# A change to a kernel

A Trainium2 kernel in raw Bass. Each change is traced through the code before it is run; then its result is given, and at the end why.

## The inputs

From the reference program:

~~~python
D_MODEL = 1024
BATCH = 1
SEQ = 512
DEPTH = 2
DA_HEADS = 8
DA_HEAD_DIM = 64
DA_WIDTH = DA_HEADS * 2 * DA_HEAD_DIM
SSD_WIDTH = D_MODEL
SSD_HEAD_DIM = 64
SSD_HEADS = SSD_WIDTH // SSD_HEAD_DIM
SSD_GROUPS = 2
SSD_STATE = 128
SSD_CONV = 4
SSD_CHUNK = 128
SSD_CONV_DIM = SSD_WIDTH + 2 * SSD_GROUPS * SSD_STATE
SW_HEADS = 16
SW_KV_HEADS = 2
SW_GQ = SW_HEADS // SW_KV_HEADS
SW_HEAD_DIM = 64
SW_WIDTH = SW_HEADS * SW_HEAD_DIM
SW_KV_WIDTH = SW_KV_HEADS * SW_HEAD_DIM
WINDOW = 128
Q_BLOCK = 128
EPS = 1e-5
N_EVEN = (DEPTH + 1) // 2
N_ODD = DEPTH // 2
EVEN_IN = 4 * DA_WIDTH + SSD_WIDTH + SSD_CONV_DIM + SSD_HEADS
EVEN_SPLITS = [DA_WIDTH, 2 * DA_WIDTH, 3 * DA_WIDTH, 4 * DA_WIDTH,
               4 * DA_WIDTH + SSD_WIDTH, 4 * DA_WIDTH + SSD_WIDTH + SSD_CONV_DIM]
ODD_IN = 2 * SW_WIDTH + 2 * SW_KV_WIDTH
ODD_SPLITS = [SW_WIDTH, SW_WIDTH + SW_KV_WIDTH, SW_WIDTH + 2 * SW_KV_WIDTH]
DEPTH_2 = 1
HEAD_DIM = 64
SB_HEADS = 4
DSA_HEADS = 4
NSA_HEADS = 4
def setup_inputs(seed=0):
    out = dict(first_inputs(seed))
    for name, value in second_inputs(seed + 1).items():
        if name != "x":
            out[name + "_2"] = value
    return out
def setup_inputs(seed=0):
    import zlib
    import numpy as np
    out = dict(_drawn_inputs(seed))
    spreads = {}
    factors = {'conv_b_a': 2.788,
     'ssd_norm_a': 3.955,
     'lambda_q1_a': 8.0,
     'lambda_k1_a': 8.0,
     'lambda_k2_a': 2.8,
     'subln_a': 6.812,
     'norm_c': 7.126,
     'b_in_c': 4.336,
     'cmp_pos_k_2': 8.0,
     'cmp_pos_v_2': 3.475,
     'norm_mem_q_2': 8.0,
     'norm_mem_kv_2': 6.816,
     'sinks_c': 4.913,
     'norm_ffn_2': 8.0}
    for name, (base, spread) in spreads.items():
        noise = np.random.default_rng([zlib.crc32(name.encode()), seed]).standard_normal(out[name].shape)
        drawn = base * np.exp(spread * noise) if base else spread * noise
        out[name] = __import__('jax').numpy.asarray(drawn.astype(out[name].dtype))
    for name, factor in factors.items():
        out[name] = (out[name] * factor).astype(out[name].dtype)
    return out
~~~

## The kernel

This version passes the check below. Parts that the changes do not touch are left out, as marked.

~~~python
import math
from contextlib import ExitStack
import concourse.bass as bass
import numpy as np
from concourse import mybir
F32 = mybir.dt.float32
F32R = mybir.dt.float32r
ALU = mybir.AluOpType
ACT = mybir.ActivationFunctionType
AXX = mybir.AxisListType.X
P = 128
D = 1024
S = 512
NT = S // P
KD = D // P
# ... lines 16 to 23 left out
NFF = FF // P
N_CMP = 31
EPS_A = 1e-5
EPS_B = 1e-6
# ... lines 28 to 48 left out
for _n, _w in [("dt_bias", 16), ("a_log", 16), ("d_skip", 16), ("sinks", 16), ("lq1", 64), ("lk1", 64),
               ("lq2", 64), ("lk2", 64)]:
    ROWS[_n] = (_at, _w)
# ... lines 52 to 58 stand in the diff
for _n, _c in STAGES:
    START[_n] = _at
    _at += _c
N_UNITS = _at
def build(nc, w_dram, x_dram, mem_dram, const_dram, cols_dram, rows_dram, big_dram, out_dram):
    ctx = ExitStack()
    with ctx:
# ... lines 66 to 69 left out
        def at(name, shape, dtype, place):
            return nc.alloc_sbuf_tensor_at(name, shape, dtype, offset=base + 4 * place)
# ... lines 72 to 78 left out
        LINE = 512
# ... lines 80 to 82 left out
        H_PLACE, HL_PLACE = take(KD * S, LINE), take(KD * S, LINE)
        h_hi = at("h_hi", [P, KD, S], F32R, H_PLACE)
        h_lo = at("h_lo", [P, KD, S], F32R, HL_PLACE)
        ARENA = take(26624, LINE)
# ... lines 87 to 89 left out
        scr = sb("scr", [P, 4096], LINE)
# ... lines 91 to 96 left out
        ps = ctx.enter_context(nc.psum_tensor("ps", [P, 8, 512], F32))
# ... lines 98 to 111 left out
        def col(name, i=0, n=1):
            a = COLS[name][0] + i
            return cols[:, a:a + n]
# ... lines 115 to 117 left out
        def part(a, shape):
# ... lines 119 to 125 left out
        ident = const("ident")
        ss = small[:, 0:64]
        ms = small[:, 64:128]
        rs = small[:, 128:192]
        neg_half = small[:, 192:256]
# ... lines 131 to 136 left out
        weights_used = lasting_sem("weights_used")
# ... lines 138 to 148 left out
        last_read = {}
        def cut_high(act, u):
            act.wait_ge(raw_loaded[u % RAW], 16 * (u // RAW + 1))
            if u in last_read:
                act.wait_ge(*last_read[u])
            elif u - CUT >= first_unit[0]:
                act.wait_ge(weights_used, u - CUT + 1)
            act.activation(cut_hi[:, u % CUT, :], raw[:, u % RAW, :], ACT.Copy).then_inc(hi_ready, 1)
# ... lines 157 to 160 left out
        def unit(pe, u):
            pe.wait_ge(lo_ready, u + 1)
            return cut_hi[:, u % CUT, :], cut_lo[:, u % CUT, :]
        def product(pe, out, left, right, start, stop):
            a = pe.matmul(out, left[0], right[0], start=start, stop=False)
            pe.matmul(out, left[0], right[1], start=False, stop=False)
            return a, pe.matmul(out, left[1], right[0], start=False, stop=stop)
# ... lines 168 to 205 left out
        class Part:
            cuts = 0
# ... lines 208 to 211 left out
            def pe(self, pe):
                pass
            def act(self, act):
                pass
            def dve(self, dve):
                pass
            def pool(self, pool):
                pass
# ... lines 220 to 231 left out
            def act(self, act):
                act.dma_start(consts[:, 0:P], const_dram[:, 0:P]).then_inc(const_loaded, 16)
                act.dma_start(cols[:, :], cols_dram).then_inc(small_loaded, 16)
                act.dma_start(rows[:, :], rows_dram.partition_broadcast(P)).then_inc(small_loaded, 16)
            def pe(self, pe):
                pe.wait_ge(const_loaded, 16)
            def dve(self, dve):
                dve.memset(neg_half, -0.5).then_inc(setup_chain, 1)
            def pool(self, pool):
                pool.wait_ge(setup_chain, 1)
        class Lambda(Part):
            def act(self, act):
                act.wait_ge(lam_dots, 2)
                act.activation(small[:, 334:336], small[:, 332:334], ACT.Exp).then_inc(lam_exps, 1)
                act.activation(small[:, 336:352], row("a_log"), ACT.Exp).then_inc(lam_exps, 1)
                act.wait_ge(tables_loaded, 16)
# ... lines 248 to 264 left out
            def pe(self, pe):
                pe.wait_ge(tables_loaded, 16)
        class Norm(Part):
# ... lines 268 to 276 left out
            def act(self, act):
                for t in range(self.nt):
                    if self.ready:
                        act.wait_ge(*self.ready(t))
                    act.activation(self.xs[:, t, :], self.src[:, t, :], ACT.Square, scale=D ** -0.5,
                                   accum_out=ss[:, t:t + 1])\
# ... lines 283 to 289 left out
                for k in range(KD):
                    act.wait_ge(self.turned, k + 1)
                    act.activation(h_hi[:, k, 0:self.n_tok], ps[:, k, 0:self.n_tok], ACT.Copy,
                                   scale=col(self.gain, k)).then_inc(self.out_hi, 1)
            def add_eps(self, dve, t):
                dve.wait_ge(self.squared, t + 1)
                dve.tensor_scalar(ms[:, t:t + 1], ss[:, t:t + 1], self.eps, None, ALU.add).then_inc(self.mean, 1)
            def scale(self, dve, t):
                dve.wait_ge(self.rooted, t + 1)
                dve.tensor_scalar(self.xs[:, t, :], self.src[:, t, :], rs[:, t:t + 1], None, ALU.mult)\
                   .then_inc(self.scaled, 1)
# ... lines 301 to 305 left out
            def dve(self, dve):
# ... lines 307 to 318 left out
                for k in range(KD):
                    dve.wait_ge(self.out_hi, k + 1)
                    dve.scalar_tensor_tensor(h_lo[:, k, 0:self.n_tok], ps[:, k, 0:self.n_tok], col(self.gain, k),
                                             h_hi[:, k, 0:self.n_tok].bitcast(F32), ALU.mult, ALU.subtract)\
                       .then_inc(self.out_lo, 1)
            def pool(self, pool):
                for t in range(self.nt):
                    pool.wait_ge(self.mean, t + 1)
                    pool.tensor_tensor(rs[:, t:t + 1], ms[:, t:t + 1], neg_half[:, 0:1], ALU.pow)\
                        .then_inc(self.rooted, 1)
            def pe(self, pe):
                if self.after:
                    pe.wait_ge(*self.after.banks_read())
                for t in range(self.nt):
                    pe.wait_ge(self.scaled, t + 1)
                    for k in range(KD):
                        last = pe.transpose(ps[:, k, t * P:(t + 1) * P], self.xs[:, t, k * P:(k + 1) * P], ident)
                        if t == self.nt - 1:
                            last.then_inc(self.turned, 1)
        class Projection(Part):
            def __init__(self, tag, stage, jobs, outs, nt=NT, banks=(0, 1, 2, 3, 4, 5, 6, 7), norm=None, low="dve", beside=None):
                self.done, self.out_act, self.out_dve = sem(tag + "_done"), sem(tag + "_out_act"), sem(tag + "_out_dve")
                self.u0, self.jobs, self.outs, self.nt, self.banks = START[stage], jobs, outs, nt, banks
                self.n = self.cuts = dict(STAGES)[stage]
                self.pe_turns, self.span = KD * len(jobs), None
                self.starts = []
                for j, job in enumerate(jobs):
                    bk = KD if job[0] == "F" else job[2]
                    self.starts += range(KD * j, KD * (j + 1), bk)
                self.norm, self.low, self.beside = norm, low, beside
                self.widths, self.last_unit = [], []
                u = 0
                for job in jobs:
                    u += 1 if job[0] == "F" else KD // job[2]
                    for _ in range(1 if job[0] == "F" else nt):
                        self.widths.append(nt * P if job[0] == "F" else job[1])
                        self.last_unit.append(u - 1)
                assert u == self.n and len(self.widths) == len(outs), (tag, u, self.n)
            def bank(self, i, n):
                return ps[:, self.banks[i % len(self.banks)], 0:n]
            def all_read(self, pe):
                for who, done in (("act", self.out_act), ("dve", self.out_dve)):
                    n = sum(o[0] == who for o in self.outs)
                    if n:
                        pe.wait_ge(done, n)
            def emptied(self, pe, i):
                n_banks = len(self.banks)
                j = max((j for j in range(i) if self.banks[j % n_banks] == self.banks[i % n_banks]), default=-1)
                if j >= 0:
                    who = self.outs[j][0]
                    n = sum(o[0] == who for o in self.outs[:j + 1])
                    pe.wait_ge(self.out_act if who == "act" else self.out_dve, n)
            def pe(self, pe):
                u, i, n_tok = self.u0, 0, self.nt * P
                for job in self.jobs:
                    if job[0] == "F":
                        self.emptied(pe, i)
                        w = unit(pe, u)
                        for k in range(KD):
# ... lines 378 to 381 left out
                            if k == 0 and u:
                                a.then_inc(weights_used, 1)
                            if k < KD - 1:
                                yield
                        z.then_inc(self.done, 1)
# ... lines 387 to 393 left out
                    for k in range(KD):
                        if k % bk == 0:
                            w = unit(pe, u)
                        for t in range(self.nt):
                            a, z = product(pe, self.bank(i + t, n),
                                           (h_hi[:, k, t * P:(t + 1) * P], h_lo[:, k, t * P:(t + 1) * P]),
                                           [v[:, (k % bk) * n:(k % bk + 1) * n] for v in w], k == 0, k == KD - 1)
                            if k % bk == 0 and t == 0 and u:
                                a.then_inc(weights_used, 1)
                            if k == KD - 1:
                                z.then_inc(self.done, 1)
                        if k % bk == bk - 1:
                            u += 1
                        yield
                    i += self.nt
            def act(self, act):
                for f in range(self.n + 1):
                    if f < self.n:
                        cut_high(act, self.u0 + f + 1)
                    for i, (who, what, dst, arg) in enumerate(self.outs):
                        if who != "act" or self.last_unit[i] != f - 1:
                            continue
                        act.wait_ge(self.done, i + 1)
                        bank = self.bank(i, self.widths[i])
                        if what == "copy":
                            act.activation(dst, bank, ACT.Copy, scale=arg).then_inc(self.out_act, 1)
                        elif what == "silu":
                            act.activation(dst, bank, ACT.Silu).then_inc(self.out_act, 1)
                        elif what == "tanh":
                            act.activation(dst, bank, ACT.Tanh, scale=arg).then_inc(self.out_act, 1)
                    if self.beside:
                        self.beside.later_act(act, f)
                    yield
            def dve(self, dve):
                for f in range(self.n + 1):
                    if self.low == "dve" and f < self.n:
                        cut_low(dve, self.u0 + f + 1)
                    for i, (who, what, dst, arg) in enumerate(self.outs):
                        if who != "dve" or self.last_unit[i] != f - 1:
                            continue
                        dve.wait_ge(self.done, i + 1)
# ... lines 435 to 454 left out
            def pool(self, pool):
                if self.low == "pool":
                    for f in range(1, self.n + 1):
                        cut_low(pool, self.u0 + f)
# ... lines 459 to 467 left out
            def act(self, act):
                for k in range(1, self.nk):
                    cut_high(act, self.u0 + k)
# ... lines 471 to 513 left out
            def pe(self, pe):
                for k in range(self.nk):
                    for t in range(NT):
                        last = pe.transpose(ps[:, k, t * P:(t + 1) * P], self.src(t, k), ident)
                    last.then_inc(self.turned, 1)
# ... lines 519 to 545 left out
            def pool(self, pool):
                for k in range(self.nk if self.gate else 0):
                    pool.wait_ge(self.out_hi, k + 1)
                    pool.tensor_tensor(self.dst(k)[1], self.gate(k), self.dst(k)[0].bitcast(F32),
                                       ALU.subtract).then_inc(self.out_lo, 1)
# ... lines 551 to 556 left out
            def pe(self, pe):
                if self.by_dve is None:
                    self.projection.all_read(pe)
                else:
                    pe.wait_ge(self.projection.out_dve, self.by_dve)
# ... lines 562 to 564 left out
            def pe(self, pe):
                pe.wait_ge(*self.attention.outputs)
        def attend(tag, units, maps=1, fill=None, squares=None, lead=None):
# ... lines 568 to 578 left out
            def pe_turns(step):
# ... lines 580 to 586 left out
            scored, maxed, expd, mixed, turned, pT_out, valued, out_done, dve_chain, esunk, squared = (
                sem(tag + "_" + m) for m in names)
# ... lines 589 to 599 left out
            NMAX, DEN, RDEN, ESINK, RATIO = 300, 308, 316, 324, 354
            class Attention(Part):
                cuts = fills
                squares_done = squared, n
                def pool(self, pool):
                    if lead:
                        lead.pool(pool, fill)
                    elif fill:
                        fill.pool(pool)
# ... lines 609 to 643 left out
                def act(self, act):
# ... lines 645 to 647 left out
                    for step in range(n + (LAG + 2 if squares else 2)):
                        for _ in range(turns(step)):
                            next(filler, None)
                        if step < n:
# ... lines 652 to 656 left out
                            for m in range(maps):
                                whole = u["mask"] is None
                                last = act.activation(prob(i, m), score(i, m) if whole else prob(i, m), ACT.Exp,
                                                      bias=stat(NMAX, i, m), scale=1.0 if whole else -1.0,
                                                      accum_out=stat(DEN, i, m))
# ... lines 662 to 741 left out
        def attend_pairs(tag, units, width, fill=None, lead=None, rest=None):
# ... lines 743 to 758 left out
                sem(tag + "_" + m) for m in names)
# ... lines 760 to 771 left out
            NMAX, DEN, RDEN, ESINK = 300, 308, 316, 324
# ... lines 773 to 775 left out
                def pool(self, pool):
                    if lead:
                        lead.pool(pool, fill)
                    elif fill:
                        fill.pool(pool)
# ... lines 781 to 938 left out
        for tok, what in ((v_tok, "copy"), (z_tok, "silu")):
# ... lines 940 to 953 left out
        units = []
# ... lines 955 to 991 left out
        gates = GateFill()
# ... lines 993 to 1003 left out
            def pe(self, pe):
                for t in range(NT):
                    last = pe.transpose(ps[:, 0, t * 16:(t + 1) * 16], dt_T[0:16, t * P:(t + 1) * P],
                                        ident[0:16, 0:16])
                last.then_inc(dt_turned, 1)
                gates.pe_turns(pe, 16)
# ... lines 1010 to 1020 left out
            def pool(self, pool):
                cut_low(pool, fill_g.u0 + 1)
# ... lines 1023 to 1140 left out
            def pool(self, pool):
                cut_low(pool, fill_g.u0 + 2)
                pool.wait_ge(*turn_out(6))
                pool.wait_ge(*turn_out(7))
                times_dt(pool, NT - 1, xdt_pool)
                cut_low(pool, fill_g.u0 + 3)
                root_heads(pool)
# ... lines 1148 to 1475 left out
        HALVES = (slice(0, 64), slice(64, 128))
# ... lines 1477 to 1515 left out
            def act(self, act):
                act.wait_ge(values_turned, 1)
                act.activation(v_tok, ps[:, 7, :].rearrange("p (t d) -> p t d", t=NT), ACT.Copy)
            def pe(self, pe):
                pe.wait_ge(norm_c.out_lo, 8)
                pe.wait_ge(in_c.out_dve, 2)
                for t in range(NT):
                    last = pe.transpose(ps[:, 7, t * P:(t + 1) * P], v_once[:, t * P:(t + 1) * P], ident)
                last.then_inc(values_turned, 1)
                pe.wait_ge(keys_c, 96)
# ... lines 1526 to 1528 left out
        units = []
# ... lines 1530 to 1543 left out
        fill_c.span = len(units) + 2
# ... lines 1545 to 1557 left out
            def act(self, act):
                for t in range(NT):
                    act.wait_ge(*self.before.ready(t))
                    act.activation(scr[:, t * D:(t + 1) * D], x[:, t, :], ACT.Square, scale=D ** -0.5,
                                   accum_out=ss[:, 32 + t:33 + t])\
                       .then_inc(self.squared, 1)
            def pool(self, pool):
                for t in range(NT):
                    pool.wait_ge(self.mean, t + 1)
                    pool.tensor_tensor(rs[:, 32 + t:33 + t], ms[:, 32 + t:33 + t], neg_half[:, 0:1], ALU.pow)\
                        .then_inc(self.rooted, 1)
            def scale(self, dve, t):
                dve.wait_ge(self.rooted, t + 1)
                dve.scalar_tensor_tensor(x[:, t, :], x[:, t, :], rs[:, 32 + t:33 + t], big_row[:, :],
                                         ALU.mult, ALU.mult).then_inc(self.scaled, 1)
            def add_eps(self, dve, t):
                dve.wait_ge(self.squared, t + 1)
                dve.tensor_scalar(ms[:, 32 + t:33 + t], ss[:, 32 + t:33 + t], self.eps, None, ALU.add)\
                   .then_inc(self.mean, 1)
# ... lines 1577 to 1583 left out
            def dve(self, dve):
                self.add_eps(dve, NT - 1)
                self.scale(dve, NT - 1)
# ... lines 1587 to 1631 left out
            def scale(self, dve, t):
                dve.wait_ge(self.rooted, t + 1)
                dve.tensor_scalar(self.xs[:, t, :], self.xs[:, t, :], rs[:, t:t + 1], None, ALU.mult)\
                   .then_inc(self.scaled, 1)
# ... lines 1636 to 1663 left out
        ft = part(0, [15, S])
        tv = part(7680, [NT, 512])
        gm = part(9728, [24, S])
# ... lines 1667 to 1677 left out
        class Mixer(Part):
# ... lines 1679 to 1683 left out
            def scale(self, j):
                return 0.125 if TILES[j] in (0, 1, 4, 5, 11, 12) else 1.0
# ... lines 1686 to 1755 left out
            def turn(self, dve, j):
# ... lines 1757 to 1802 left out
        fill_m2 = Projection("in_m2", "in_m2", [("F",)] * 10,
# ... lines 1804 to 1816 left out
        class StickBreaking(Part):
            cuts = fill_m2.n
            def pool(self, pool):
                fill_m2.pool(pool)
# ... lines 1821 to 1906 left out
            def dve(self, dve):
                filler = fill_m2.dve(dve)
                def softplus(h):
# ... lines 1910 to 1918 left out
                    for b in range(NT):
                        dve.wait_ge(sb_hi, 4 * h + b + 1)
                        dve.tensor_tensor(spl(spl_lo, h, b, b), nab[:, b, b * P:S], spl(spl_hi, h, b, b).bitcast(F32),
                                          ALU.subtract).then_inc(sb_sp, 1)
# ... lines 1923 to 1938 left out
                for _ in filler:
                    pass
        sel = arena[:, 25088:26624]
        sel_at = (None, 0, 256, 640)
# ... lines 1943 to 1969 stand in the diff
                                   col("pos", half * 16, 16).unsqueeze(2).broadcast_to([P, 16, N_CMP]),
                                   ALU.add).then_inc(cm_blocks, 1)
        mem_x = part(5632, [2, D])
        mem_loaded = sem("mem_loaded")
        class Selection:
            span = 17
            costs = [w + 187 if r < P // 8 else w // 4 for w in (256, 384, 512) for r in range(P // 8 + 1)]
            def rounds(self, step):
                share = sum(self.costs) * min(step, self.span) // self.span
                return sum(sum(self.costs[:r + 1]) <= share for r in range(len(self.costs)))
# ... lines 1980 to 1987 stand in the diff
                    for h in range(4):
                        i = 4 * (t - 1) + h
                        hp = (h % 2) * 64
                        if i >= 6:
                            pe.wait_ge(ix_relu, i - 5)
                        elif i == 5:
                            pe.wait_ge(sb_out, 16)
                        pe.matmul(ps[:, i % 6, 0:w], ft[hp:hp + 64, 2 + h // 2, t * P:(t + 1) * P],
                                  ft[hp:hp + 64, 7, 0:w], start=True, stop=True).then_inc(ix_scored, 1)
# ... lines 1997 to 2000 left out
            def act(self, act, filler):
                act.wait_ge(norm_m.x_out, NT)
                act.dma_start(big_row[:, :], big_dram[1, :].partition_broadcast(P)).then_inc(big_loaded, 16)
                act.dma_start(mem_x, mem_dram.rearrange("(t p) d -> p t d", p=P)).then_inc(mem_loaded, 16)
# ... lines 2005 to 2011 left out
                for t in range(NT):
                    act.activation(tv[:, t, 452:464], tv[:, t, 452:464], ACT.Tanh, scale=0.5).then_inc(gates_done, 1)
# ... lines 2014 to 2048 left out
        units = []
        for j, (kt, vo) in enumerate(((8, 320), (9, 384))):
            for t in range(NT):
                w = (t + 1) * P
                for h in (0, 2):
                    units.append(dict(q=[token(ft[r, 4 + h // 2, :], t) for r in HALVES],
                                      k=[ft[r, kt, 0:w] for r in HALVES], w=w,
                                      mask=const("causal")[:, S - w:S], slope=[1.0, 1.0],
# ... lines 2057 to 2142 stand in the diff
                units.append(dict(q=[token(ft[r, h // 2, :], t) for r in HALVES], k=[ft[r, 6, 0:w] for r in HALVES],
                                  w=w, mask=selected(t) if t else const("causal")[:, S - w:S], slope=[1.0, 1.0],
                                  v=[[tv[:, b, 256:320]] * 2 for b in range(t + 1)],
# ... lines 2146 to 2152 stand in the diff
            sem(m) for m in cs_names)
        cs_flat, cs_turned_p = scr[:, 0:512], scr[:, 512:1024]
        cs_p = cs_flat.rearrange("p (i n) -> p i n", n=32)
        cs_p4 = cs_flat.rearrange("p (t h n) -> p t h n", t=NT, h=4)
        cs_max, cs_den = small[:, 816:832], small[:, 832:848]
        def per_row(a):
# ... lines 2159 to 2166 stand in the diff
            [("act", "copy", mem_kT[:, 0, :], 1.0), ("dve", "copy", mem_kT[:, 1, :], 1.0),
             ("act", "copy", mem_v[:, 0, :], 1.0), ("dve", "copy", mem_v[:, 1, :], 1.0)], nt=2, banks=(0, 1, 5, 6),
            norm=norm_kv)
        class CompressedKeys(Part):
            cuts = fill_kv.n
            def pe(self, pe):
                filler = fill_kv.pe(pe)
# ... lines 2174 to 2188 stand in the diff
                for t in range(NT):
                    last = pe.transpose(ps[:, 4, t * P:(t + 1) * P], cs_flat[:, t * P:(t + 1) * P], ident)
# ... lines 2191 to 2197 stand in the diff
                    if t % 2:
                        last.then_inc(cs_valued, 1)
# ... lines 2200 to 2218 stand in the diff
                    links[0] += 1
                    ins.then_inc(cs_chain, 1)
                    dve.wait_ge(cs_chain, links[0])
# ... lines 2222 to 2233 stand in the diff
                link(dve.tensor_scalar(cs_den, cs_den, 1e-30, None, ALU.max))
                link(dve.reciprocal(cs_den, cs_den))
                gate = tv[:, :, 452:464].rearrange("p t (h g) -> p t h g", g=3)[:, :, :, 0]
# ... lines 2237 to 2244 stand in the diff
                for i in range(2):
                    dve.wait_ge(cs_valued, i + 1)
                    dve.tensor_tensor(o_abc[:, 2 * i:2 * i + 2, 512:768], ps[:, 2 + i, :].rearrange("p (t d) -> p t d", t=2),
# ... lines 2248 to 2255 stand in the diff
        turn_o = Turn("om", lambda t, k: o_abc[:, t, k * P:(k + 1) * P],
# ... lines 2257 to 2259 left out
        m_sum = scr[:, 0:4096].rearrange("p (j s) -> p j s", j=8)
        m_new = part(6144, [4, S])
        class Up(Part):
            cuts, nk = 6, 8
            u0 = START["up"]
            out_lo = merged_lo
            def wait_bank(self, pe, b):
                pe.wait_ge(up_gated, 17 + b)
            def pe(self, pe):
                pe.wait_ge(turn_o.out_lo, 6)
                for i in range(24):
# ... lines 2271 to 2275 left out
                    for k in range(2):
# ... lines 2277 to 2279 left out
                        if j + k == 0:
                            a.then_inc(weights_used, 1)
# ... lines 2282 to 2313 left out
            def low(self, dve, j):
# ... lines 2315 to 2330 left out
        up = Up()
# ... lines 2332 to 2339 left out
        fill_q.span, fill_q.starts = 3, (0, KD - 1)
        units = []
# ... lines 2342 to 2359 left out
        class FeedForward(Part):
            done, silu, prod, hi, lo = (sem(m) for m in ("ff_done", "ff_silu", "ff_prod", "ff_hi", "ff_lo"))
            cuts = 2 * NFF
# ... lines 2363 to 2403 left out
        class GatedUnits:
            nk, out_lo = NFF, FeedForward.lo
# ... lines 2406 to 2445 left out
def kernel(**inputs):
# ... lines 2447 to 2450 left out
    def feature(w):
        for j in range(w.shape[1] // P):
            stream.append(w[:, j * P:(j + 1) * P].reshape(KD, P, P).transpose(1, 0, 2).reshape(P, UNIT))
# ... lines 2454 to 2477 left out
    names = ["q_a", 256, "k_a", 256, "v_a", 256, "q_b", 256, "k_b", 64, "v_b", 64, "q_idx", 256, "k_idx", 64,
             "w_idx", 4, "q_c", 256, "k_cmp", 64, "v_cmp", 64, "k_sel", 64, "v_sel", 64, "k_win", 64, "v_win", 64,
             "g_c", 12, "g_merge", 3072]
    p, at = {}, 0
    for name, n in zip(names[::2], names[1::2]):
        p[name] = w[:, at:at + n]
        at += n
    feature(np.concatenate([p["q_b"], p["q_idx"], p["q_c"], p["k_b"], p["k_idx"], p["k_sel"], p["k_win"],
# ... lines 2486 to 2495 stand in the diff
    for half in range(2):
# ... lines 2497 to 2500 left out
    feature(a["w_mem_q_2"][0])
# ... lines 2502 to 2534 left out
~~~

## The check

Each version is built for the chip and then run in the instruction-level simulator with its race detector on. The run must end, and the outputs must be finite and agree with the reference within bounds. A version can fail by a data race, a semaphore race, a deadlock, NaN or inf, wrong values, a read of memory that it has not written, or a refusal by the build. The simulator fills memory that was never written with NaN and refuses most reads of bytes that still belong to an earlier tile.

## Change 1, to the kernel above

~~~diff
--- before.py
+++ after.py
@@ -52,7 +52,7 @@
     _at += _w
 N_ROWS = _at
 STAGES = [("in_a", 33), ("in_a2", 12), ("in_a3", 8), ("out_a", 16), ("in_c", 10), ("in_c2", 8), ("out_c", 8), ("in_m", 17),
-          ("in_m2", 10), ("in_m3", 14), ("cmp", 4), ("mem_kv", 4), ("up", 6),
+          ("in_m2", 10), ("in_m3a", 3), ("cmp", 4), ("in_m3b", 11), ("mem_kv", 4), ("up", 6),
           ("out_m", 8), ("mem_q", 1), ("mem_q2", 1), ("mem_out", 2), ("ffn_in", 2 * NFF), ("ffn_out", NFF)]
 START = {}
 _at = 0
@@ -1943,27 +1943,32 @@
         relu_at = ((), (0, 256, 512, 768), (1024, 1408, 1792, 2176), (2560, 3072, 3584, 0))
         ix_scored, ix_relu, ix_sum, ix_top, ix_sel, gate_m2 = (
             sem(m) for m in ("ix_scored", "ix_relu", "ix_sum", "ix_top", "ix_sel", "gate_m2"))
-        fill_m3 = Projection("in_m3", "in_m3", [("F",)] * 14,
-                             [("act", "tanh", gm[:, 10 + j, :], 0.5) for j in range(14)], banks=(6, 7), low="pool")
+        fill_m3a = Projection("in_m3a", "in_m3a", [("F",)] * 3,
+                              [("act", "tanh", gm[:, 10 + j, :], 0.5) for j in range(3)], banks=(6, 7), low="pool")
+        fill_m3b = Projection("in_m3b", "in_m3b", [("F",)] * 11,
+                              [("act", "tanh", gm[:, 13 + j, :], 0.5) for j in range(11)],
+                              banks=(6, 6, 7, 6, 7, 6, 7, 6, 7, 6, 7), low="pool")
         def selected(t):
             return sel[:, sel_at[t]:sel_at[t] + (t + 1) * P]
         def relu_of(t, h):
             return scr[:, relu_at[t][h]:relu_at[t][h] + (t + 1) * P]
         blocks = part(1024, [32, 32])
-        block_hi = at("block_hi", [P, 32, 32], F32R, H_PLACE)
-        block_lo = at("block_lo", [P, 32, 32], F32R, HL_PLACE)
+        block_hi = at("block_hi", [P, 32, 64], F32R, ARENA + 17920)
+        block_lo = at("block_lo", [P, 32, 64], F32R, ARENA + 19968)
+        both_blocks = part(17920, [64, 64])
         hid_k = small[:, 848:880]
         hid_v4 = small[:, 400:528]
         kc_T = small[:, 528:560]
         vc_diag = small[:, 560:816]
-        gelued = at("gelued", [32, 256], F32, H_PLACE + 2048)[:, :]
+        gelued = at("gelued", [64, P], F32, ARENA + 1024)[:, :]
         cm_zero, cm_diag, cm_blocks, cm_hi, cm_lo, cm_hid, cm_gelu, cm_turned, cm_hidden, cm_two, cm_out = (
             sem(m) for m in ("cm_zero", "cm_diag", "cm_blocks", "cm_hi", "cm_lo", "cm_hid", "cm_gelu", "cm_turned",
                              "cm_hidden", "cm_two", "cm_out"))
         def make_blocks(pool):
             pool.wait_ge(ix_scored, 12)
             pool.memset(blocks, 0.0).then_inc(cm_zero, 1)
-            pool.wait_ge(cm_zero, 1)
+            pool.memset(both_blocks, 0.0).then_inc(cm_zero, 1)
+            pool.wait_ge(cm_zero, 2)
             src = ft[:, 10, :].rearrange("p (n j) -> p j n", j=16)
             for half in range(2):
                 pool.tensor_tensor(blocks[:, half * 16:half * 16 + 16, 0:N_CMP], src[:, :, half:half + N_CMP],
@@ -1980,8 +1985,10 @@
             def pool(self, pool, fill):
                 for f in range(1, fill.n + 1):
                     cut_low(pool, fill.u0 + f)
-                    if f == 7:
+                    if f == 1:
                         make_blocks(pool)
+                    if f == 15:
+                        norm_kv.roots(pool)
             def pe(self, pe, filler):
                 for t in range(1, NT):
                     w = (t + 1) * P
@@ -2057,86 +2064,99 @@
                                       v=[[tv[:, b, vo:vo + 64]] * 2 for b in range(t + 1)],
                                       out=o_abc[:, t, 512 + h * 64:512 + (h + 2) * 64],
                                       gate=tv[:, t, 453 + j + 3 * h:457 + j + 3 * h:3], add=j == 1))
-        class Compression(Part):
-            n = cuts = 4
-            pe_turns = 32
-            u0 = START["cmp"]
+        class GatesAndBlocks(Part):
+            n = cuts = fill_m3a.n + 4 + fill_m3b.n
+            u0, u_cmp = fill_m3a.u0, START["cmp"]
+            pe_turns, span = KD * (fill_m3a.n + fill_m3b.n + 1), 26
+            plan = {8: "gates a", 16: "gates a", 18: "blocks high", 20: "blocks low", 24: "gates a, cut 1", 28: "cut 2",
+                    32: "cut 3", 36: "cut 4", 42: "gelu", 46: "hidden", 52: "out",
+                    84: "square 0", 92: "square 1", 100: "eps", 108: "scale 0", 116: "scale 1"}
+            plan.update({KD * (fill_m3a.n + 2 + f): "gates b" for f in range(1, fill_m3b.n)})
+            steps = sorted(plan)
+            starts = tuple(f - KD for f in steps)
             def pe(self, pe):
-                pe.wait_ge(cm_lo, 1)
+                yield from fill_m3a.pe(pe)
+                pe.wait_ge(fill_m3a.out_act, 2)
+                pe.wait_ge(cm_lo, 2)
                 for q in range(4):
-                    w = unit(pe, self.u0 + q)
+                    w = unit(pe, self.u_cmp + q)
                     for l in range(8):
-                        for j in range(2):
-                            rows_j = slice(j * 64, j * 64 + 64)
-                            a, z = product(pe, ps[0:32, 6 + j, 0:P],
-                                           (block_hi[rows_j, q * 8 + l, :], block_lo[rows_j, q * 8 + l, :]),
-                                           [v[rows_j, l * P:(l + 1) * P] for v in w], q + l == 0, q * 8 + l == 31)
-                            if l + j == 0:
-                                a.then_inc(weights_used, 1)
+                        a, z = product(pe, ps[0:64, 7, 0:P], (block_hi[:, q * 8 + l, :], block_lo[:, q * 8 + l, :]),
+                                       [v[:, l * P:(l + 1) * P] for v in w], q + l == 0, q * 8 + l == 31)
+                        if l == 0:
+                            a.then_inc(weights_used, 1)
                         if q * 8 + l == 31:
                             z.then_inc(cm_hid, 1)
-                        yield
-                pe.wait_ge(cm_gelu, 2)
-                for j in range(2):
-                    pe.transpose(ps[:, 6 + j, P:P + 32], gelued[:, j * P:(j + 1) * P], ident[0:32, 0:32])\
-                      .then_inc(cm_turned, 1)
-                pe.wait_ge(cm_hidden, 2)
-                pe.matmul(ps[:, 6, 0:32], col("w2", 0, P), hid_k, start=True, stop=True)
-                pe.matmul(ps[:, 7, 0:64], hid_v4, col("w2", P, 64), start=True, stop=True).then_inc(cm_two, 1)
+                        if l % 2:
+                            yield
+                pe.wait_ge(fill_m3a.out_act, 3)
+                gate_turns = fill_m3b.pe(pe)
+                for turn in range(KD * fill_m3b.n):
+                    if turn == 6:
+                        pe.wait_ge(cm_gelu, 1)
+                        pe.transpose(ps[:, 7, 256:320], gelued, ident[0:64, 0:64]).then_inc(cm_turned, 1)
+                    if turn == 12:
+                        pe.wait_ge(cm_hidden, 2)
+                        pe.matmul(ps[:, 7, 0:32], col("w2", 0, P), hid_k, start=True, stop=True)
+                        pe.matmul(ps[:, 7, 32:96], hid_v4, col("w2", P, 64), start=True, stop=True).then_inc(cm_two, 1)
+                    if turn == 2 * KD:
+                        pe.wait_ge(cm_out, 5)
+                    next(gate_turns)
+                    yield
             def act(self, act):
-                act.wait_ge(fill_m3.done, fill_m3.n)
-                act.wait_ge(cm_blocks, 2)
-                act.activation(block_hi[:, :, :], blocks, ACT.Copy).then_inc(cm_hi, 1)
+                gates_a, gates_b = fill_m3a.act(act), fill_m3b.act(act)
+                next(gates_a)
                 yield
-                yield
-                for q in range(1, 5):
-                    cut_high(act, self.u0 + q)
+                for f in self.steps:
+                    what = self.plan[f]
+                    if what.startswith("gates a"):
+                        next(gates_a)
+                    elif what == "gates b":
+                        next(gates_b)
+                    elif what == "blocks high":
+                        act.wait_ge(cm_blocks, 2)
+                        for j, r in enumerate(HALVES):
+                            act.activation(block_hi[r, :, 32 * j:32 * j + 32], blocks[r, :, :], ACT.Copy).then_inc(cm_hi, 1)
+                    elif what == "gelu":
+                        act.wait_ge(cm_hid, 1)
+                        act.activation(gelued, ps[0:64, 7, 0:P], ACT.Gelu_apprx_tanh).then_inc(cm_gelu, 1)
+                        next(gates_b)
+                    elif what.startswith("square"):
+                        norm_kv.square(act, int(what[-1]))
+                    if "cut" in what:
+                        cut_high(act, self.u_cmp + int(what[-1]))
                     yield
-                act.wait_ge(cm_hid, 1)
-                for j in range(2):
-                    act.activation(gelued[:, j * P:(j + 1) * P], ps[0:32, 6 + j, 0:P], ACT.Gelu_apprx_tanh)\
-                       .then_inc(cm_gelu, 1)
+                for _ in gates_b:
+                    pass
             def dve(self, dve):
                 dve.memset(vc_diag, 0.0).then_inc(cm_diag, 1)
                 yield
-                dve.wait_ge(cm_hi, 1)
-                dve.tensor_tensor(block_lo[:, :, :], blocks, block_hi[:, :, :].bitcast(F32), ALU.subtract)\
-                   .then_inc(cm_lo, 1)
-                for _ in range(5):
+                for f in self.steps:
+                    what = self.plan[f]
+                    if what == "blocks low":
+                        for j, r in enumerate(HALVES):
+                            dve.wait_ge(cm_hi, j + 1)
+                            dve.tensor_tensor(block_lo[r, :, 32 * j:32 * j + 32], blocks[r, :, :],
+                                              block_hi[r, :, 32 * j:32 * j + 32].bitcast(F32), ALU.subtract)\
+                               .then_inc(cm_lo, 1)
+                    elif what == "hidden":
+                        dve.wait_ge(cm_turned, 1)
+                        dve.tensor_copy(hid_k, ps[:, 7, 256:288]).then_inc(cm_hidden, 1)
+                        dve.tensor_copy(hid_v4.rearrange("p (h n) -> p h n", h=4),
+                                        ps[:, 7, 288:320].unsqueeze(1).broadcast_to([P, 4, 32])).then_inc(cm_hidden, 1)
+                    elif what == "out":
+                        dve.wait_ge(cm_two, 1)
+                        dve.tensor_copy(kc_T, ps[:, 7, 0:32]).then_inc(cm_out, 1)
+                        dve.wait_ge(cm_diag, 1)
+                        for h in range(4):
+                            rows_h = slice(32 * h, 32 * h + 32)
+                            dve.tensor_copy(vc_diag[rows_h, h * 64:(h + 1) * 64], ps[rows_h, 7, 32:96]).then_inc(cm_out, 1)
+                    elif what == "eps":
+                        for t in range(2):
+                            norm_kv.add_eps(dve, t)
+                    elif what.startswith("scale"):
+                        norm_kv.scale(dve, int(what[-1]))
                     yield
-                dve.wait_ge(cm_turned, 2)
-                dve.tensor_copy(hid_k, ps[:, 6, P:P + 32]).then_inc(cm_hidden, 1)
-                dve.tensor_copy(hid_v4.rearrange("p (h n) -> p h n", h=4),
-                                ps[:, 7, P:P + 32].unsqueeze(1).broadcast_to([P, 4, 32])).then_inc(cm_hidden, 1)
-                dve.wait_ge(cm_two, 1)
-                dve.tensor_copy(kc_T, ps[:, 6, 0:32]).then_inc(cm_out, 1)
-                dve.wait_ge(cm_diag, 1)
-                for h in range(4):
-                    rows_h = slice(32 * h, 32 * h + 32)
-                    dve.tensor_copy(vc_diag[rows_h, h * 64:(h + 1) * 64], ps[rows_h, 7, 0:64]).then_inc(cm_out, 1)
-        class GatesThenBlocks(Part):
-            n = cuts = fill_m3.n + Compression.n
-            u0, blocks, rest = fill_m3.u0, Compression(), 12
-            pe_turns, span = KD * (fill_m3.n - 1) + rest + Compression.pe_turns, None
-            starts = (*range(0, KD * (fill_m3.n - 1), KD), KD * (fill_m3.n - 1) + 2,
-                      KD * fill_m3.n, *range(KD * (fill_m3.n - 1) + rest, KD * (fill_m3.n - 1) + rest + Compression.pe_turns, KD))
-            def pe(self, pe):
-                yield from fill_m3.pe(pe)
-                for _ in range(self.rest):
-                    yield
-                yield from self.blocks.pe(pe)
-            def act(self, act):
-                gate_turns = fill_m3.act(act)
-                for _ in range(fill_m3.n):
-                    next(gate_turns)
-                    yield
-                for _ in gate_turns:
-                    pass
-                yield from self.blocks.act(act)
-            def dve(self, dve):
-                for _ in range(fill_m3.n):
-                    yield
-                yield from self.blocks.dve(dve)
         for t in range(NT):
             w = (t + 1) * P
             for h in (0, 2):
@@ -2146,7 +2166,7 @@
                                   out=o_abc[:, t, 256 + h * 64:256 + (h + 2) * 64]))
                 if t:
                     units[-1]["mask_ready"] = (ix_sel, t)
-        other_attentions = attend_pairs("swa", units, S, fill=GatesThenBlocks(), lead=Selection())
+        other_attentions = attend_pairs("swa", units, S, fill=GatesAndBlocks(), lead=Selection())
         cs_names = ["cs_scored", "cs_chain", "cs_shifted", "cs_exp", "cs_prob", "cs_turned", "cs_pT", "cs_valued",
                     "cs_out"]
         cs_scored, cs_chain, cs_shifted, cs_exp, cs_prob, cs_turned, cs_pT, cs_valued, cs_out = (
@@ -2159,8 +2179,40 @@
             return a.unsqueeze(2).broadcast_to([P, 16, 32])
         def per_tile(name):
             return const(name).rearrange("p (t n) -> p t n", t=NT).unsqueeze(2).broadcast_to([P, NT, 4, 32])
-        norm_kv = Norm("norm_kv", mem_x, 2, EPS_B, "norm_mem_kv", scr[:, 1024:3072].rearrange("p (t d) -> p t d", t=2),
-                       lambda t: (mem_loaded, 16))
+        class MemoryNorm(Norm):
+            def square(self, act, t):
+                act.wait_ge(mem_loaded, 16)
+                act.wait_ge(cm_turned, 1)
+                if t:
+                    act.wait_ge(self.squared, t)
+                act.activation(part(1024, [1, D])[:, 0, :], mem_x[:, t, :], ACT.Square, scale=D ** -0.5,
+                               accum_out=ss[:, t:t + 1]).then_inc(self.squared, 1)
+            def roots(self, pool):
+                for t in range(2):
+                    pool.wait_ge(self.mean, t + 1)
+                    pool.tensor_tensor(rs[:, t:t + 1], ms[:, t:t + 1], neg_half[:, 0:1], ALU.pow).then_inc(self.rooted, 1)
+            def pe(self, pe):
+                pe.wait_ge(self.scaled, 2)
+                for k in range(KD):
+                    if k == 5:
+                        pe.wait_ge(*other_attentions.outputs)
+                    if k == 6:
+                        pe.wait_ge(cs_shifted, 1)
+                    for t in range(2):
+                        last = pe.transpose(ps[:, k, t * P:(t + 1) * P], self.xs[:, t, k * P:(k + 1) * P], ident)
+                    last.then_inc(self.turned, 1)
+            def act(self, act):
+                for k in range(KD):
+                    act.wait_ge(self.turned, k + 1)
+                    act.activation(h_hi[:, k, 0:self.n_tok], ps[:, k, 0:self.n_tok], ACT.Copy,
+                                   scale=col(self.gain, k)).then_inc(self.out_hi, 1)
+            def dve(self, dve):
+                for k in range(KD):
+                    dve.wait_ge(self.out_hi, k + 1)
+                    dve.scalar_tensor_tensor(h_lo[:, k, 0:self.n_tok], ps[:, k, 0:self.n_tok], col(self.gain, k),
+                                             h_hi[:, k, 0:self.n_tok].bitcast(F32), ALU.mult, ALU.subtract)\
+                       .then_inc(self.out_lo, 1)
+        norm_kv = MemoryNorm("norm_kv", mem_x, 2, EPS_B, "norm_mem_kv", mem_x)
         mem_kT, mem_v = part(25088, [2, 256]), part(25600, [2, 256])
         fill_kv = Projection(
             "mem_kv", "mem_kv", [("F",)] * 2 + [("T", 256, 4)],
@@ -2174,15 +2226,14 @@
                 def fill_unit():
                     for _ in range(KD):
                         next(filler)
-                pe.wait_ge(cm_out, 1)
+                pe.wait_ge(fill_m3b.out_act, fill_m3b.n)
                 for i in range(16):
                     t, h = i // 4, i % 4
                     hp = (h % 2) * 64
                     at_s = (2 * t + h // 2) * 32
-                    last = pe.matmul(ps[:, h % 2, at_s:at_s + 32], ft[hp:hp + 64, 4 + h // 2, t * P:(t + 1) * P],
+                    last = pe.matmul(ps[:, 6 + h % 2, at_s:at_s + 32], ft[hp:hp + 64, 4 + h // 2, t * P:(t + 1) * P],
                                      kc_T[hp:hp + 64, :], start=True, stop=True)
                 last.then_inc(cs_scored, 1)
-                pe.wait_ge(cs_shifted, 1)
                 norm_kv.pe(pe)
                 fill_unit()
                 pe.wait_ge(cs_prob, 1)
@@ -2191,7 +2242,6 @@
                 last.then_inc(cs_turned, 1)
                 fill_unit()
                 pe.wait_ge(cs_pT, 1)
-                pe.wait_ge(cm_out, 5)
                 for t in range(NT):
                     last = pe.matmul(ps[:, 2 + t // 2, t % 2 * 256:(t % 2 + 1) * 256],
                                      cs_turned_p[:, t * P:(t + 1) * P], vc_diag, start=True, stop=True)
@@ -2200,19 +2250,15 @@
                 for _ in filler:
                     pass
             def act(self, act):
-                norm, filler = norm_kv.act(act), fill_kv.act(act)
-                next(norm)
+                filler = fill_kv.act(act)
                 act.wait_ge(cs_shifted, 1)
                 act.activation(cs_flat, cs_flat, ACT.Exp).then_inc(cs_exp, 1)
                 next(filler)
-                for _ in norm:
-                    pass
+                norm_kv.act(act)
                 act.wait_ge(cs_turned, 1)
                 act.activation(cs_turned_p, ps[:, 4, :], ACT.Copy).then_inc(cs_pT, 1)
                 for _ in filler:
                     pass
-            def pool(self, pool):
-                norm_kv.pool(pool)
             def dve(self, dve):
                 links = [0]
                 def link(ins):
@@ -2222,12 +2268,10 @@
                 dve.wait_ge(cs_scored, 1)
                 for odd in range(2):
                     link(dve.tensor_tensor(cs_p4[:, :, odd::2, :],
-                                           ps[:, odd, 0:256].rearrange("p (t h n) -> p t h n", t=NT, h=2),
+                                           ps[:, 6 + odd, 0:256].rearrange("p (t h n) -> p t h n", t=NT, h=2),
                                            per_tile("cmp_neg")[:, :, 0:2, :], ALU.add))
                 link(dve.tensor_reduce(cs_max, cs_p, AXX, ALU.max))
                 dve.tensor_tensor(cs_p, cs_p, per_row(cs_max), ALU.subtract).then_inc(cs_shifted, 1)
-                norm = norm_kv.dve(dve)
-                next(norm)
                 dve.wait_ge(cs_exp, 1)
                 link(dve.tensor_tensor(cs_p4, cs_p4, per_tile("cmp01"), ALU.mult))
                 link(dve.tensor_reduce(cs_den, cs_p, AXX, ALU.add))
@@ -2237,8 +2281,7 @@
                 den4 = cs_den.rearrange("p (t h) -> p t h", t=NT)
                 link(dve.tensor_tensor(den4, den4, gate, ALU.mult))
                 dve.tensor_tensor(cs_p, cs_p, per_row(cs_den), ALU.mult).then_inc(cs_prob, 1)
-                for _ in norm:
-                    pass
+                norm_kv.dve(dve)
                 filler = fill_kv.dve(dve)
                 next(filler)
                 next(filler)
@@ -2248,8 +2291,8 @@
                                       o_abc[:, 2 * i:2 * i + 2, 512:768], ALU.add).then_inc(cs_out, 1)
                 for _ in filler:
                     pass
-        last_read[START["in_m3"] + 1] = fill_m2.done, fill_m2.n
-        last_read[START["mem_kv"] + 1] = cm_hid, 1
+        last_read[START["in_m3a"] + 1] = fill_m2.done, fill_m2.n
+        last_read[START["mem_kv"] + 1] = fill_m3b.done, fill_m3b.n
         run(StickBreaking(), other_attentions, CompressedKeys())
         o_parts = halves("o_abc", ARENA, ARENA + 3072, 6)
         recycle()
@@ -2486,10 +2529,11 @@
                             p["k_cmp"], p["v_cmp"], p["q_a"], p["k_a"]], 1))
     chunk(np.concatenate([p["v_a"], p["v_b"], p["v_sel"], p["v_win"], p["w_idx"], p["g_c"],
                           np.zeros((D, 48), np.float32)], 1), 512, 2)
-    feature(p["g_merge"])
+    feature(p["g_merge"][:, 0:13 * P])
     w1 = [a[n][0].reshape(4, 8, 64, P).transpose(0, 2, 1, 3).reshape(4, 64, UNIT) for n in ("cmp_w1_k_2", "cmp_w1_v_2")]
     for q in range(4):
         stream.append(np.concatenate([w1[0][q], w1[1][q]], 0))
+    feature(p["g_merge"][:, 13 * P:])
     kv = a["w_mem_kv_2"][0]
     feature(kv[:, 0:256])
     chunk(kv[:, 256:512], 256, 4)
~~~

### Trace

1. Hunks in order.
 - STAGES: `in_m3` 14 becomes `in_m3a` 3, `cmp` 4, `in_m3b` 11.
 - `fill_m3a` has banks (6,7) and gm rows 10..12. `fill_m3b` has banks (6,6,7,6,7,6,7,6,7,6,7) and rows 13..23.
 - `block_hi`/`block_lo` move to ARENA+17920/19968 with 64 columns. `both_blocks` and `gelued` are placed in the arena, with an added memset on `cm_zero`.
 - Selection.pool: `make_blocks` at f==1, `norm_kv.roots` at f==15.
 - `GatesAndBlocks` replaces `Compression`/`GatesThenBlocks`: a plan of steps, bank 7, `cm_*` semaphores.
 - `MemoryNorm`: square, eps, roots and scale move into the attention, in place in `mem_x`.
 - CompressedKeys: scores go to banks 6 and 7, waits move, its pool method goes.
 - `last_read` keys and values change, and the weight stream is reordered.

2. Does the stream match the stages? `in_m2` 10 plus `in_m3a` 3 is 13 tiles, `g_merge[:, 0:13*P]`. Then come four `cmp` units, then 24-13 = 11 tiles. They match.

3. Arena overlap. gm starts at 9728, so 17920 is row 16. `block_hi` covers rows 16..19 and `block_lo` rows 20..23. Could a gate output overwrite them early? Row 16 is `fill_m3b` output 3, behind `act.wait_ge(self.done, i + 1)` from a PE matmul later than every block product, and matmuls complete in order. The memset waits for `ix_scored` 12, and that score sequence passes `pe.wait_ge(sb_out, 16)`. `blocks` and `gelued` both start at 1024. Gelu waits for `cm_hid`, which follows `cm_lo` 2, so `blocks` has been read. The square's discard output at 1024 waits for `cm_turned`. These close.

4. Block product shapes. The left operand is [128,64], the weights are [128,128], and the output is ps[0:64,7,0:128]. Off-diagonal zeros come from `both_blocks`, ordered by `pool.wait_ge(cm_zero, 2)`. The transpose [64,128] gives columns 256:320, with keys in 256:288 and values in 288:320. Those indices agree. The zeros are written through an F32 alias and read as F32R; the Trainium skill does not say whether a builder objects.

5. Bank 7 handover. Output 1 of m3a is read before the block product, by `pe.wait_ge(fill_m3a.out_act, 2)`. The w2 products wait for `cm_hidden` 2. m3b job 2, the first on bank 7, starts at turn 16 behind `pe.wait_ge(cm_out, 5)`. Ordered.

6. ACT by hand. The initial `next(gates_a)` is f=0 and cuts u0+1. Steps 8 and 16 do f=1 and f=2, cutting u0+2 and cmp+0. Step 24 does f=3 (output 2) and cuts cmp+1. Steps 28, 32 and 36 cut cmp+2, cmp+3 and B, where B = START["in_m3b"]. At 42, after gelu, `next(gates_b)` is f=0 and cuts B+1. At 48, f=1 first calls `cut_high(act, B+2)` and afterwards emits output 0.

7. What does `cut_high(B+2)` wait for? The code is `act.wait_ge(weights_used, u - CUT + 1)`. CUT's assignment is left out. The `last_read` entries name only START+1: the old `mem_kv`+1 waited for `cm_hid`, the end of unit `mem_kv`-1, and `in_m3`+1 waited for all of `fill_m2`, whose last unit is START-1. Unit START+1 thus takes over the slot of START-1, so CUT = 2. The wait is then `weights_used` >= B+1. Unit 0 does not increment (`if k == 0 and u`), so value B+1 means that unit B+1's first product has completed.

8. Can PE reach that product? Unit B+1 is m3b job i=1. `self.emptied(pe, 1)` runs before `unit(pe, u)`. `banks[1 % 11]` is 6 and `banks[0]` is 6, so j=0, who="act", n=1, and PE waits `fill_m3b.out_act` >= 1. The only increment to 1 is ACT's output 0.

9. Where is output 0? `last_unit[0]` is 0, so it is emitted at f=1, in the loop after `if f < self.n: cut_high(act, self.u0 + f + 1)`. ACT's own queue is strict FIFO. ACT therefore waits for `weights_used` B+1 before issuing output 0, and PE waits for output 0 before issuing the matmul that gives B+1. Could another increment supply the count? Units up to B give exactly B, and later units are behind PE's own wait. B+2 is no `last_read` key among the printed ones. Nothing breaks the cycle.

10. Does the same pattern exist with alternating banks? In m3a with (6,7), job f waits for output f-2, which ACT issued at f-1, before the cut at f. That works. In m3b, job 2 has no earlier use of bank 7. Job 3 (bank 6) needs output 1, emitted at f=2 before the cut at f=3. Only job 1, with two consecutive 6s, closes the loop.

11. Might the step plan emit output 0 in another place? "gelu" calls `next(gates_b)` once, which is f=0 and has no output since `last_unit[i] != -1`. The next call is step 48. No other code increments `fill_m3b.out_act`.

12. Remaining places. The two squares are ordered with eps by `squared`. Pool's roots at f==15 need eps at step 100, while PE first needs unit 16 at turn 112; the order is plausible, though the interleaving lines are left out. The early `make_blocks` holds back later Pool cuts until `ix_scored` 12; units 0 and 1 allow 16 PE turns first, and the Selection lines that would show the number used are left out. Compressed scores put partition halves 0 and 64 in banks 6 and 7 separately, so row tiles do not share a bank. Transposes 0..4 precede `other_attentions.outputs`; the attention's bank map is left out. Bank 6 and 7 transposes wait for `cs_shifted`.

13. Weighing. The cycle of steps 7 to 9 holds on every schedule: ACT at the cut of unit B+2, PE at `emptied(1)`. It rests on CUT = 2, inferred from the `last_read` entries. With CUT = 3 the wait would be for B only, and the cycle would vanish. Nothing earlier was found to fail. The forecast is a hang during `other_attentions`.

Verdict before the run: it deadlocks (chance of passing: 14 in 100).

### Result

The version read memory that it had not written, or went out of bounds.

~~~text
RuntimeError: Attempt to read data for sbuf tensor block_hi_8015 (id: 33) accessed memory that's potentially conflicting with
  - arena_54 (line 71, 
~~~

## Trying a fix

The message refuses a read of `block_hi`, id 33, whose bytes conflict with `arena_54`; its line 71 is the allocation in `at`, and the rest is cut. The change widened `block_hi` to 64 columns. ACT writes two diagonal 32-column blocks through that name, but `pool.memset(both_blocks, 0.0)` writes the off-diagonal zeros through the arena. The product reads all 64 columns, so half its bytes still belong to `arena`. `block_lo` has the same slip. The zeros must be written through `block_hi` and `block_lo` before `cm_blocks`. Subtracting the zeroed `blocks` from itself does that with the F32R output form already in use. A separate fault, steps 7 to 9, lies behind it: unit `START["in_m3b"] + 2` needs a `last_read` entry naming job 0, its slot's last reader.

~~~diff
--- before.py
+++ after.py
@@ -1956,5 +1956,4 @@
         block_hi = at("block_hi", [P, 32, 64], F32R, ARENA + 17920)
         block_lo = at("block_lo", [P, 32, 64], F32R, ARENA + 19968)
-        both_blocks = part(17920, [64, 64])
         hid_k = small[:, 848:880]
         hid_v4 = small[:, 400:528]
@@ -1968,6 +1967,9 @@
             pool.wait_ge(ix_scored, 12)
             pool.memset(blocks, 0.0).then_inc(cm_zero, 1)
-            pool.memset(both_blocks, 0.0).then_inc(cm_zero, 1)
-            pool.wait_ge(cm_zero, 2)
+            pool.wait_ge(cm_zero, 1)
+            for both in (block_hi, block_lo):
+                for j in range(2):
+                    pool.tensor_tensor(both[:, :, 32 * j:32 * j + 32], blocks, blocks, ALU.subtract).then_inc(cm_zero, 1)
+            pool.wait_ge(cm_zero, 5)
             src = ft[:, 10, :].rearrange("p (n j) -> p j n", j=16)
             for half in range(2):
@@ -2293,4 +2295,5 @@
                     pass
         last_read[START["in_m3a"] + 1] = fill_m2.done, fill_m2.n
+        last_read[START["in_m3b"] + 2] = fill_m3b.done, 1
         last_read[START["mem_kv"] + 1] = fill_m3b.done, fill_m3b.n
         run(StickBreaking(), other_attentions, CompressedKeys())
~~~

Every byte of both block tensors now gets its last write through the name that the products use. One memset and four subtractions make `cm_zero` 5, waited for before `blocks` changes. The new `last_read` entry lets ACT cut the unit after job 0 and then empty bank 6 for job 1. Risks are the longer Pool prelude, the left-out `cut_low` and interleaving lines, and an unseen ordering fault in the moved norm. Passing is somewhat more likely than not. Chance of passing: 66 in 100.

The patched version failed with a semaphore race.

~~~text
SemaphoreRace: DVE (I-10924) increments semaphore 104:lo_ready from 141 to 142 and is not ordered after SP (I-8076)'s wait for it >= 141, which can be met by Pool (I-11010) (incremented it to 141) and also by this update: on hardware the wait may pass after either.
~~~

### A second try, on top of the first

The refused read is gone and the run now reaches the memory projection, where a fault hidden until now shows. The new STAGES sum puts `START["mem_kv"]` at 140. `Selection.pool` cuts that unit last, at f==18, and its Pool increment makes `lo_ready` 141. `fill_kv` then cuts unit 141 on DVE, making 142. Formerly `norm_kv.pool` ran after that last Pool cut, and DVE's wait for `rooted` ordered 142 after 141. The change moved the roots to f==15, three cuts before it, so DVE's increment follows neither Pool's increment nor SP's wait. An increment is safe when ordered after those that the wait counted. DVE must therefore wait for 141 just before `fill_kv.dve`, the only printed place where cuts of this stream pass from Pool to DVE without such an edge.

~~~diff
--- before.py
+++ after.py
@@ -2285,4 +2285,5 @@
                 dve.tensor_tensor(cs_p, cs_p, per_row(cs_den), ALU.mult).then_inc(cs_prob, 1)
                 norm_kv.dve(dve)
+                dve.wait_ge(lo_ready, START["mem_kv"] + 1)
                 filler = fill_kv.dve(dve)
                 next(filler)
~~~

The added wait is met only after Pool's increment to 141, and DVE's own increment to 142 follows it in the same queue, which restores the lost edge. Pool's last cut needs only ACT's high cut from the attention and nothing that DVE does later, so no cycle is seen. A later read or bank reuse that also leaned on the old Pool handover could still race in left-out lines, but most of the changed section has already run. Chance of passing: 80 in 100.

The patched version passed the check.

The run confirms that the added wait removes the semaphore race, by restoring the edge from Pool's last cut to DVE's; the patched version was not run on a chip. DVE's first low cut there now waits for Pool's last one. The `last_read` entry was not tested alone. `cut_low` and other handovers of `lo_ready` stand in left-out lines, so that no other handover lacks its edge rests on the run and not on the printed code.

## Why change 1 failed

The deciding rule for the read is the check's: it refuses most reads of bytes that still belong to another tile, whatever their value. The old kernel copied the whole of the narrower block under its own name. The new zeros were in place and ordered before the matmul, so only the checker objects here: on a chip (not run) the products would read the right zeros.

For a wait for at least a count, a later increment is safe when it is ordered after the wait, or after the increments that the wait counted. The old DVE norm code met the second condition before it made its first low cut. Without that, DVE's increment could stand in for Pool's, and a chip could let the wait pass before Pool's cut is done.

The cycle of steps 7 to 9 is a separate matter: a queue may not wait for a count that depends on its own later output.

The trace in hindsight. Step 4 went wrong. It saw that the off-diagonal zeros "come from `both_blocks`", closed the matter by `pool.wait_ge(cm_zero, 2)`, and asked only whether a builder objects to the alias. It assumed that order and values suffice. Comparing the ACT write's 32 columns with the matmul's 64 would have shown which bytes `block_hi` never received under its own name. Step 3 likewise asked only about timing.

Step 12 followed the roots to f==15 only to see whether they come in time. It did not ask what the old place of the norm's Pool work had ordered, and so missed the handover of `lo_ready` from Pool to DVE.

Step 13's "Nothing earlier was found to fail" passes over the block products, which precede all `fill_m3b` jobs.

The cycle of steps 7 to 9 counts correctly, given the inferred CUT = 2. No run reached it unmended: the first try already let ACT cut unit B+2 after job 0. It is likely a real second fault, which would also hang a chip (not run).

To carry over. When a change zeroes a buffer through one allocation and reads it through another at the same address, compare the regions written under the reader's own name with the full extent of the read, apart from checking order. When it moves a step that waits and signals, list what the old place ordered, counts shared by two engines included.
